# A change to a kernel

A Trainium2 kernel in Tile. Each change is traced through the code before it is run; then its result is given, and at the end why.

## The inputs

From the reference program:

~~~python
D_MODEL = 1024
BATCH = 1
SEQ = 512
DEPTH = 1
PLE_DIM = 256
ML_HEADS = 4
ML_DQK = 128
ML_DV = 256
ML_CONV = 4
ML_CHUNK = 64
SW_Q_HEADS = 16
SW_KV_HEADS = 4
SW_HEAD_DIM = 64
SW_WINDOW = 128
D_FF = 4 * D_MODEL
EPS = 1e-6
ML_QK_W = ML_HEADS * ML_DQK
ML_V_W = ML_HEADS * ML_DV
SW_Q_W = SW_Q_HEADS * SW_HEAD_DIM
SW_KV_W = SW_KV_HEADS * SW_HEAD_DIM
SPLIT_SIZES = (2 * ML_QK_W, ML_V_W, ML_V_W, 2 * ML_HEADS, SW_Q_W, SW_KV_W, SW_KV_W, D_MODEL, D_MODEL)
N_IN = sum(SPLIT_SIZES)
kernel_name = "hybrid_mlstm_swa_sink_parallel_block"
_drawn_inputs = setup_inputs
def setup_inputs(seed: int = 0) -> dict:
    key = jax.random.key(seed)
    ks = jax.random.split(key, 20)
    f32 = jnp.float32
    nrm = lambda k, shape, s: jax.random.normal(k, shape, f32) * s
    gain = lambda k, shape: 1.0 + 0.05 * jax.random.normal(k, shape, f32)
    b_if = jnp.concatenate([
        0.1 * jax.random.normal(ks[3], (DEPTH, ML_HEADS), f32),
        3.0 + 0.5 * jax.random.normal(ks[4], (DEPTH, ML_HEADS), f32),
    ], axis=-1)
    return {
        "x": jax.random.normal(ks[0], (BATCH, SEQ, D_MODEL), f32),
        "p": jax.random.normal(ks[1], (DEPTH, BATCH, SEQ, PLE_DIM), f32),
        "norm_mix_g": gain(ks[2], (DEPTH, D_MODEL)),
        "w_in": nrm(ks[5], (DEPTH, D_MODEL, N_IN), D_MODEL ** -0.5),
        "conv_qk": nrm(ks[6], (DEPTH, ML_CONV, 2 * ML_QK_W), ML_CONV ** -0.5),
        "b_if": b_if,
        "mlstm_norm_g": gain(ks[7], (DEPTH, ML_V_W)),
        "sinks": nrm(ks[8], (DEPTH, SW_Q_HEADS), 0.5),
        "w_branch_a": nrm(ks[9], (DEPTH, ML_V_W, D_MODEL), ML_V_W ** -0.5),
        "w_branch_b": nrm(ks[10], (DEPTH, SW_Q_W, D_MODEL), SW_Q_W ** -0.5),
        "w_out": nrm(ks[11], (DEPTH, D_MODEL, D_MODEL), D_MODEL ** -0.5),
        "norm_mlp_g": gain(ks[12], (DEPTH, D_MODEL)),
        "w_up": nrm(ks[13], (DEPTH, D_MODEL, D_FF), D_MODEL ** -0.5),
        "w_down": nrm(ks[14], (DEPTH, D_FF, D_MODEL), D_FF ** -0.5),
        "norm_ple_g": gain(ks[15], (DEPTH, D_MODEL)),
        "w_ple_gate": nrm(ks[16], (DEPTH, D_MODEL, D_MODEL), D_MODEL ** -0.5),
        "w_ple_proj": nrm(ks[17], (DEPTH, PLE_DIM, D_MODEL), PLE_DIM ** -0.5),
        "final_norm_g": gain(ks[18], (D_MODEL,)),
    }
def setup_inputs(seed=0):
    import zlib
    import numpy as np
    out = dict(_drawn_inputs(seed))
    spreads = {}
    factors = {'mlstm_norm_g': 3.946, 'sinks': 24.968, 'norm_ple_g': 26.211}
    for name, (base, spread) in spreads.items():
        noise = np.random.default_rng([zlib.crc32(name.encode()), seed]).standard_normal(out[name].shape)
        drawn = base * np.exp(spread * noise) if base else spread * noise
        out[name] = __import__('jax').numpy.asarray(drawn.astype(out[name].dtype))
    for name, factor in factors.items():
        out[name] = (out[name] * factor).astype(out[name].dtype)
    return out
~~~

## The kernel

This version passes the check below. Parts that the changes do not touch are left out, as marked.

~~~python
from contextlib import ExitStack
import numpy as np
import concourse.bass as bass
import concourse.tile as tile
from concourse import mybir
from concourse._compat import with_exitstack
from concourse.masks import make_identity
F32 = mybir.dt.float32
F32R = mybir.dt.float32r
AF = mybir.ActivationFunctionType
ALU = mybir.AluOpType
AX = mybir.AxisListType
P = 128
S = 512
D = 1024
NT = S // P
KT = D // P
EPS = 1e-6
# ... lines 19 to 21 left out
DFF = 4096
PLE = 256
NACT = 34
WB = 4
WRB = 4
LOOK = 2
LMB = 4
class Plan:
    def __init__(self, tc):
        self.tc, self.tasks, self.at, self.end = tc, [], {}, {}
    def add(self, engine, cost, emit, after=(), late=0.15):
        self.tasks.append((engine, cost, emit, list(after), late))
        return len(self.tasks) - 1
    def last(self, engine):
        return [i for i, t in enumerate(self.tasks) if t[0] == engine][-1:]
    def run(self):
        n = len(self.tasks)
        then = [[] for _ in range(n)]
        for i, t in enumerate(self.tasks):
            for d in t[3]:
                then[d].append(i)
        due, at = [0.0] * n, 0.0
        for i, t in enumerate(self.tasks):
            due[i] = at if t[0] == "PE" else 1e9
# ... lines 46 to 53 stand in the diff
            del ready[i]
            for ins in emit():
                self.tc.keep_in_program_order(ins)
                self.end[engine] = ins.ins
            if engine != "none":
                open_[engine] = begin + cost
# ... lines 60 to 66 stand in the diff
def block_kernel(
    ctx: ExitStack,
    tc: tile.TileContext,
    x: bass.AP,
    p: bass.AP,
    w_qkml: bass.AP,
    w_vml: bass.AP,
    w_o: bass.AP,
    w_vsif: bass.AP,
    w_qsw: bass.AP,
    w_ksw: bass.AP,
    w_ga: bass.AP,
    w_gb: bass.AP,
    w_a: bass.AP,
    w_b: bass.AP,
    w_out: bass.AP,
    w_up: bass.AP,
    w_upb: bass.AP,
    w_down: bass.AP,
    w_pg: bass.AP,
    w_pp: bass.AP,
    g_mix: bass.AP,
    g_ml: bass.AP,
    g_mlp: bass.AP,
# ... lines 91 to 96 left out
):
    nc = tc.nc
    V, A, G, T = nc.vector, nc.scalar, nc.gpsimd, nc.tensor
    def pool(stack, name, **kw):
        return stack.enter_context(tc.tile_pool(name=name, bufs=1, reuse_waits="tile", **kw))
# ... lines 102 to 107 left out
    tp_ = pool(ctx, "tk", side="right")
    c1 = pool(st_s, "c1", side="right")
    sp = pool(st_s, "sp", side="right")
    pp = pool(st_p, "pp", space=PSUM)
    n_names = [0]
    def nm(s):
        n_names[0] += 1
        return f"{s}_{n_names[0]}"
    def ps_g():
        return pp.tile([P, 512], F32, tag="g", bufs=2, name=nm("psg"))
    def ps_t():
        return pp.tile([P, 512], F32, tag="t", bufs=2, name=nm("pst"))
    def ps_a():
        return pp.tile([P, 1024], F32, tag="a", bufs=2, name=nm("psa"))
# ... lines 122 to 130 left out
    def big_hl(n):
        hl = [bp.tile([P, KT, 512], F32R, tag="big", bufs=2, name=nm(n)) for _ in range(2)]
# ... lines 133 to 137 left out
    def small(n, w, bufs=4):
        return cp.tile([P, w], F32, tag=f"{n}{w}", bufs=bufs, name=nm(n))
    def r32(t):
        return t.bitcast(F32)
    last_low = [None]
    def split(dst, src, scale=None):
        if scale is None:
            A.copy(dst[0], src)
            last_low[0] = V.tensor_sub(dst[1], src, r32(dst[0]))
        else:
            done = A.activation(dst[0], src, AF.Copy, scale=scale)
            V.scalar_tensor_tensor(dst[1], src, scale, r32(dst[0]), ALU.mult, ALU.subtract)
            return done
    def split_by_transfer(dst, src):
        A.copy(dst[0], src)
        A.activation(dst[1], src, AF.Copy, scale=-1.0)
        return nc.gpsimd.dma_start(out=r32(dst[1]), in_=src, accum_op=ALU.add)
    def load_raw(src, n):
        raw = wp.tile([P, 1024], F32, tag="wr", bufs=WRB, name=nm("wr"))
        nc.sync.dma_start(out=raw[:, :n], in_=src)
        return raw
    def load_w(src, n, dims, raw=None, cast=False):
        if raw is None:
            raw = load_raw(src, n)
# ... lines 162 to 168 left out
    def pairs(a, b):
        return [(a[0], b[0]), (a[0], b[1]), (a[1], b[0])]
    last_mm = [None]
    def chain(ps, ops, first, last, parts=False):
        for i, (l, r) in enumerate(ops):
            last_mm[0] = T.matmul(ps, l, r, start=first and i == 0, stop=last and i == len(ops) - 1, skip_group_check=parts)
    def quads(src, tags):
        t = []
        for i in range(len(tags)):
            if tags[i] == "wr":
                raw = wp.tile([P, 1024], F32, tag="wr", bufs=WRB, name=nm("wr"))
            else:
                raw = sp.tile([P, 1024], F32, tag=tags[i], bufs=LMB if tags[i] == "lm" else 2, name=nm("wq"))
# ... lines 182 to 184 left out
    def mm_T(ps, w, acts, first=True, last=True):
        ops = []
        for k in range(len(acts)):
            ops += pairs([q[:, k, :] for q in w], acts[k])
        chain(ps, ops, first, last)
    def mm_tok(ps, w, acts, m, first=True, last=True):
        ops = []
# ... lines 192 to 211 left out
    def cols(src, n, name, pool=cp):
# ... lines 213 to 224 left out
        for t, src in zip(early[k], (p, w_pp[0])):
# ... lines 226 to 249 left out
    def stir(n, bank=0):
# ... lines 251 to 268 left out
    def early_part(k):
        parts = []
        for i, t in enumerate(early[k]):
            hl = act_hl("eh")
# ... lines 273 to 283 left out
    e1, _ = early_part(1)
# ... lines 285 to 297 left out
    def norm(m):
        xn = tok_scratch("xn")
        ss = small("ss", 1)
        A.activation(xn, xt[m], AF.Square, accum_out=ss)
        rs = rstd_of(ss, D)
        for c in range(2):
            o = slice(c * 512, (c + 1) * 512)
            done = V.scalar_tensor_tensor(xn[:, o], xt[m][:, o], rs, gmix[:, o], ALU.mult, ALU.mult)
        return xn, done.ins
    turned = [None]
    def columns(m, xn):
# ... lines 309 to 316 left out
        for k in range(0, KT, n):
            dst = [t[:, k : k + n, m * P : (m + 1) * P] for t in h2]
            src = (ps if m % 2 else halves[k // 4]).rearrange("p (k c) -> p k c", k=n)
# ... lines 320 to 328 left out
        hl = [wp.tile([P, 1024], F32R, tag=t, bufs=WB, name=nm(t))[:, : n * 264] for t in ("wh", "wl")]
# ... lines 330 to 350 left out
        xn2, _ = norm(2)
# ... lines 352 to 361 left out
        ps = ps_g()
# ... lines 363 to 368 left out
    def proj_T(wd, i, bank=ps_g):
        ps = bank()
# ... lines 371 to 376 left out
        hi, lo = [r32(t[:, :, :P]) for t in h2]
# ... lines 378 to 383 left out
    A11, A12, A22 = h_part(1, 1), h_part(1, 2), h_part(2, 2)
# ... lines 385 to 393 left out
        for kh in range(2):
# ... lines 395 to 398 left out
    s1, s1h = h_sum("s1", hf_part(2, 1), hf_part(2, 2), ALU.add)
    s2, s2h = h_sum("s2", s1h, hf_part(1, 1), ALU.subtract)
    S2 = h_split(s2)
    S1 = h_split(s1)
# ... lines 403 to 408 left out
        ps = ps_t()
        mm_T(ps, load_w(w_ksw[i], KT * P, KT) if i else wk0, hT)
        both = [act_r("kk"), act_r("kk")]
# ... lines 412 to 422 left out
        ps = proj_T(w_qsw, i)
# ... lines 424 to 430 left out
    S3, S4 = [], []
    def late_sums():
        s4, _ = h_sum("s4", hf_part(1, 2), s2h, ALU.subtract)
        s3, _ = h_sum("s3", hf_part(1, 1), hf_part(2, 1), ALU.subtract)
# ... lines 435 to 437 left out
    def seven(form, prod, X, Y, Z, b, post, own_first=False, sums_late=False):
        b11, b12, b21, b22 = b
# ... lines 440 to 455 left out
        own = last_mm[0].ins
# ... lines 457 to 490 left out
        X, Y, Z = [b[:, :512], b[:, 512:]], [ps_t(), ps_t()], [ps_g(), ps_g()]
        def prod(ps, f, w, kh, first, last=False):
            for t in range(2):
                ops = []
                for k in range(2):
                    ops += pairs([h[:, t * P : (t + 1) * P] for h in f[2 * kh + k]], [h[:, k, :] for h in w])
                chain(ps[t], ops, first and kh == 0, last and kh == 1, True)
        seven(lambda r: load_w(None, 1024, 2, r), prod, X, Y, Z, [raws[2 * i : 2 * i + 2] for i in range(4)], post, own_first, sums_late)
    def post_by_tokens(done):
        keep = {}
# ... lines 501 to 518 left out
        two = lambda t: t.rearrange("p (h d) -> p h d", h=2)
# ... lines 520 to 535 left out
    def row(n):
        return c1.tile([P, 512], F32, tag="row", bufs=NH, name=nm(n))
# ... lines 538 to 556 left out
        A.activation(lf, lf, AF.Exp, scale=-1.0)
        A.activation(lf, lf, AF.Ln, bias=1.0)
# ... lines 559 to 575 left out
        A.activation(em, mst, AF.Exp, scale=-1.0)
# ... lines 577 to 593 left out
    def gate_proj(wd, beside={}):
# ... lines 595 to 601 left out
            def prod(ps, f, w, _, first, last=False):
                for t in range(2):
                    ops = []
                    for k in range(4):
                        ops += pairs([h[:, k, t * P : (t + 1) * P] for h in w], f[k])
                    chain(ps[:, t, :] if ps is X else ps[t], ops, first, last, True)
            def both(op, o, ps, *k):
                if ps is X:
                    op(o, ps, *k)
                else:
                    for t in range(2):
                        op(o[:, t, :], ps[t], *[a[:, t, :] for a in k])
# ... lines 614 to 645 left out
        ps = proj_T(w_qkml, i)
        acc = act_f("acc")
        A.activation(acc, ps, AF.Copy, scale=cw[:, i * 4 + 3 : i * 4 + 4])
# ... lines 649 to 661 left out
        k0 = max(n - 1, 0) * P
# ... lines 663 to 680 left out
        V.tensor_reduce(mx, lm3, AX.X, ALU.max, negate=True)
# ... lines 682 to 715 left out
        sums = {n: swa_sum(kp, terms[n]) for n in reversed(ns)}
# ... lines 717 to 763 left out
    def ml_decay(h):
# ... lines 765 to 774 left out
        for s in range(NT):
            for t in range(s, NT):
                src = dg if t == s else pr
# ... lines 778 to 784 left out
    def ml_scores(h):
        two, one = ps_a(), ps_t()
        psc = [two[:, :512], two[:, 512:896], one[:, :256], one[:, 256:]]
        q, k = qk[h], qk[4 + h]
        for s in range(NT):
            n0 = min(s, 2) * P
            ops = pairs([t[:, s * P : (s + 1) * P] for t in k], [t[:, n0:] for t in q])
# ... lines 792 to 794 left out
        hl = []
# ... lines 796 to 801 left out
    def ml_out(h):
# ... lines 803 to 805 left out
        for half in (1, 0):
            pn = ps_a().rearrange("p (n c) -> p n c", n=2)
            for t in (2 * half, 2 * half + 1):
                for s in range(t + 1):
                    hi, lo = [q[:, (t - s) * P : (t - s + 1) * P] for q in wT[s]]
# ... lines 811 to 835 left out
    t2 = [None] * 8
    def branch_b(i):
        ps = ps_g()
        mm_T(ps, load_w(w_b[i], KT * P, KT, cast=True), yb)
        t2[i] = act_f("gb")
        V.tensor_mul(t2[i], ps, gate_of(gbd, i))
    def ya_of(h):
        both = ps_a() if h % 2 else None
# ... lines 844 to 860 left out
        for _ in range(1 if h else 2):
# ... lines 862 to 881 left out
    def merge(i):
        ps = ps_t() if i == KT - 1 else ps_g()
# ... lines 884 to 887 left out
        if i % 2 == 0:
            t = act_r("mg")
            own = [t[:, :256], t[:, 256:]]
            split(own, sg[:, 256:])
            F11.append(own)
        else:
            own = act_hl("mg")
# ... lines 895 to 898 left out
    def merge_sums(even, odd):
# ... lines 900 to 906 left out
        def parts(two, src):
            hl = act_hl("ms")
# ... lines 909 to 913 left out
    xk = [tk("xk")[:, :D] for _ in range(NT)]
# ... lines 915 to 919 left out
                t = wp.tile([P, 1024], F32, tag="wr", bufs=WRB, name=nm("wr"))
# ... lines 921 to 943 left out
    def ps_g():
        return pp.tile([P, 512], F32, tag="g", bufs=2, name=nm("psg"))
    def columns_of(dst, k, g):
        ps = pair()[:, 0, :]
# ... lines 948 to 950 left out
    def two_columns_of(dst, k, g):
        ps = pair()
        for c in range(2):
            for m in range(NT):
                T.transpose(ps[:, c, m * P : (m + 1) * P], xk[m][:, (k + c) * P : (k + c + 1) * P], ident)
        return [split(dst[k + c], ps[:, c, :], g[:, k + c : k + c + 1]) for c in range(2)][1]
    def up_w(f):
        return load_w(w_up[f], KT * P, KT)
    x1b = [t.rearrange("p k c -> p (k c)") for t in big_hl("x1")[0]]
    X1 = [[t[:, j * 1792 : (j + 1) * 1792] for t in x1b] for j in range(2)]
    def x1_of(k):
        return [t[:, k % 2 * 512 : (k % 2 + 1) * 512] for t in X1[k // 2]]
    def out_proj():
        b11, b12, b21, b22 = b_out
        X = [ps_g(), ps_g()]
        Y, Z = [[t[:, 0, :], t[:, 1, :]] for t in (pair(), pair())]
        def form(raw):
            return load_w(None, 1024, 2, raw)
        def half(ps, f, w, kh, first, last):
            for t in range(2):
                ops = []
                for k in range(2):
                    ops += pairs([h[:, t * P : (t + 1) * P] for h in f[2 * kh + k]], [h[:, k, :] for h in w])
                chain(ps[t], ops, first and kh == 0, last and kh == 1, True)
        def prod(ps, f, b, first, last):
            for kh in range(2):
                half(ps, f, form(b[kh]), kh, first, last)
        def part_of(r, c, t):
            return xk[t + (2 if r == 1 else 0)][:, (c - 1) * 512 : c * 512]
        def acc(ps, r, c):
            for t in range(2):
                o = part_of(r, c, t)
                V.tensor_add(o, ps[t], o)
        prod(X, F11, b11, True, False)
        q1 = [act_f("q1") for _ in range(2)]
        for t in range(2):
            copied = A.copy(q1[t], X[t])
        with tc.issue_after(copied.ins):
            later()
        for r, c in ((2, 1), (2, 2), (1, 2)):
            for t in range(2):
                nc.gpsimd.dma_start(out=part_of(r, c, t), in_=q1[t], accum_op=ALU.add)
        for kh in range(2):
            V.tensor_add(b11[kh], b12[kh], b11[kh])
        prod(X, F12, b21, False, True)
        acc(X, 1, 1)
        with tc.issue_after(last_mm[0].ins):
            prod(Z, G2, b11, True, False)
        acc(Z, 2, 1)
        prod(Y, G3, b12, True, False)
        acc(Y, 2, 2)
        for kh in range(2):
            V.tensor_sub(b21[kh], b21[kh], b11[kh])
            V.tensor_sub(b11[kh], b22[kh], b11[kh])
        prod(Z, G1, b11, False, False)
        acc(Z, 2, 2)
        prod(Y, F22, b21, False, True)
        acc(Y, 2, 1)
        half(Z, G4, form(b22[0]), 0, False, False)
        two_columns_of([x1_of(k) for k in range(4)], 0, gmlp)
# ... lines 1011 to 1027 stand in the diff
    st_m, st_n = ExitStack(), ExitStack()
    np_ = pool(st_n, "np")
# ... lines 1030 to 1071 stand in the diff
    def load_raw_to(t, src):
        nc.sync.dma_start(out=t, in_=src)
        return t
    def wr():
        return wp.tile([P, 1024], F32, tag="wr", bufs=WRB, name=nm("wr"))
    def new_uf():
# ... lines 1078 to 1125 stand in the diff
        parts = []
        def high():
            parts.extend(wp.tile([P, 1024], F32R, tag=t, bufs=WB, name=nm(t)) for t in ("wh", "wl"))
            return [A.copy(parts[0], slots[user])]
        def low():
            return [V.tensor_sub(parts[1], slots[user], r32(parts[0]))]
        free = [forms[-WB]["use"]] if len(forms) >= WB else []
        h = plan.add("ACT", HI, high, deps + free + [w["hi"] for w in forms[-1:]])
        lo = plan.add("DVE", LO, low, [h] + free)
# ... lines 1135 to 1146 stand in the diff
    def sca(cost, op, deps):
        return plan.add("ACT", cost, lambda: [op()], deps)
    done_with = {}
# ... lines 1150 to 1155 stand in the diff
        tag = "wr" if i % 2 == 0 else "wd"
        name = [(i, n) for n in ("b11", "b21", "b12", "b22")]
        l11, l21, l12, l22 = [load(tag, w_upb[4 * i - 8 + n], u) for u, n in zip(name, (0, 2, 1, 3))]
        b11, b21, b12, b22 = name
        keep = {}
        def half(ps):
            return ps[:, :, :256]
        def two(t):
            return t.rearrange("p (a b) -> p a b", a=2)
        def fs():
            return keep["fs"]
        def begin():
            keep["fs"], hl = F(), new_uf()
            uf_of[i] = hl
        def prod(ps, b, user, deps, first, last, more=([], [])):
            w = form(user, 4, deps)
            def side(t):
                def emit(got):
                    ops = []
                    for j in range(4):
                        ops += pairs([h[:, j, t * P : (t + 1) * P] for h in got], x1_block(j, b))
# ... lines 1177 to 1193 stand in the diff
            else:
                read = dep = [vec(0.61, lambda: V.tensor_add(two(keep[k]), half(ps), two(keep[k])), dep)]
                dep = [sca(0.55, lambda: A.activation(keep[k], keep[k], AF.Relu), dep)]
            made = sca(0.55, lambda: A.activation(flat(fs()[:, slot : slot + 1]), keep[k], AF.Square), dep + done_with.get("F", []))
            done_with[k] = [made]
            return read, made
        def part(b, dep):
            o = {A11: 1, A22: 2, A12: 3}[b]
            return split_tasks(
                lambda: [t[:, b * 512 : (b + 1) * 512] for t in uf_of[i]], lambda: flat(fs()[:, o : o + 1]), 512, [dep]
# ... lines 1204 to 1211 stand in the diff
        t4 = vec(LO, lambda: V.tensor_sub(slots[b21], slots[b21], slots[b11]), [t2, w2["lo"]])
        t1 = vec(LO, lambda: V.tensor_sub(slots[b11], slots[b22], slots[b11]), [t4, w6["lo"]])
        read, c11 = result(1, Y, [w2["use"], k1, begun_set], "k1")
        done_with[id(Y)] = read
        a11 = part(A11, c11)
        w5 = prod(Z, S1, b11, [t1], True, False, (done_with.get(id(Z), []), []))
        k2 = kept("k2", X, w6["use"], done_with.get("k2", []))
        w7 = prod(X, S3, b12, [t3], False, False, ([k2], []))
        k5 = kept("k5", Z, w5["use"], done_with.get("k5", []))
        w3 = prod(Z, S4, b22, [l22], False, True, ([k5], []))
        read, c22 = result(2, X, [w7["use"], k5], "k5")
        a22 = part(A22, c22)
        w4 = prod(X, A22, b21, [t4], False, True, (read, []))
        read, c12 = result(3, Z, [w3["use"], k2], "k2")
        done_with[id(Z)] = read
# ... lines 1227 to 1237 stand in the diff
            slots["last", l] = [w["lo"]]
        slots["last", l22].append(t1)
        ready[i] = {A11: a11, A12: a12, A22: a22, S1: last, S2: last, S3: last, S4: last}
    G1_ = []
    uf_of = {}
    def down(q, ready):
        names = ("b11", "b21", "b12", "b22")
        src = {
            (n, kh): ("wr" if i < 2 else "wd", w_down[q * 8 + 4 * kh + (0, 2, 1, 3)[i]], (q, n, kh, "d"))
            for i, n in enumerate(names)
            for kh in range(2)
        }
        ld = {k: load(*v) for k, v in src.items()}
        raw = lambda n, kh: slots[q, n, kh, "d"]
        X, Y, Z = role
        Gb = G1_
        if q == 3:
            Y = Gb
        def prod(ps, a, user, kh, deps, first, last, more=([], [])):
            w = form((q, user, kh, "d"), 2, deps)
            def side(t):
                def emit(got):
                    ops = []
                    for k in range(2):
                        o = a * 512 + k * 256 + t * P
# ... lines 1263 to 1269 stand in the diff
        def acc(ps, toks, n, deps):
            def one(t):
# ... lines 1272 to 1311 stand in the diff
    def ple_rows():
        ep = scratch[0]
        t = load_raw(p, 1024)
# ... lines 1315 to 1326 stand in the diff
        down(q, ready)
    plan.run()
    for engine in ("SP", "ACT"):
        ctx.enter_context(tc.issue_after(plan.end[engine]))
    st_m.close()
    scratch = [pool(st_n, "ep")]
    pT = ple_rows()
    wp1 = load_w(w_pp[1], 2 * 512, 2)
    st_n.close()
    tp = pool(ctx, "tp")
    pe = [tp.tile([P, D], F32, name=nm("pe")) for _ in range(NT)]
    gfin = tp.tile([P, D], F32, name="gfin")
    nc.sync.dma_start(out=gfin, in_=g_fin.broadcast_to([P, D]))
    glast = tp.tile([P, D], F32, name="glast")
    for m in range(NT):
        nc.gpsimd.dma_start(out=pe[m][:, :512], in_=ped[:, m, :])
    def ple(m):
        ps = ps_g()
        mm_tok(ps, wp1, pT, m)
        return A.copy(pe[m][:, 512:], ps)
    x2b, x2 = big_hl("x2")
    turned_2 = []
    for k in range(0, KT, 2):
        evicted = two_columns_of(x2, k, gple)
        turned_2.append(evicted.ins)
# ... lines 1352 to 1355 left out
    fs = cp.tile([P, NT, 4], F32, name="fs")
    with tc.issue_after(evicted.ins):
        for m in range(NT):
            junk = tp.tile([P, D], F32, tag="junk", bufs=1, name=nm("junk"))
            ss = small("ss", 1)
            A.activation(junk, xk[m], AF.Square, accum_out=ss)
            rk.append(rstd_of(ss, D))
    def tmp(n):
        return tp.tile([P, 512], F32, tag="tmp", bufs=8, name=nm(n))
    def gate(m, c, n, ps, s=None):
        sg = tmp("sgp")
        A.activation(sg[:, :n], ps, AF.Sigmoid, scale=rk[m])
        if m == NT - 1 and s is not None:
            tc.keep_in_program_order(nc.scalar.preload_act_table_set("sqrt_and_others"))
        pr = tmp("prod")[:, :n]
        V.tensor_mul(pr, sg[:, :n], pe[m][:, c : c + n])
        part = xk[m][:, c : c + n]
        V.tensor_add(part, part, pr)
        if s is None:
            A.activation(sg[:, :n], part, AF.Square, accum_out=fs[:, m, c // 256 : c // 256 + 1])
            return None
        ss = one("fss")
        V.tensor_tensor_reduce(sg[:, :n], part, part, 1.0, s, ALU.mult, ALU.add, ss)
        return ss
    def one(n):
        return tp.tile([P, 1], F32, tag=n, bufs=4, name=nm(n))
    def inv_sqrt(ss):
        bits, y, t = one("bits"), one("iy"), one("it")
        I = mybir.dt.int32
        V.tensor_scalar(bits.bitcast(I), ss.bitcast(I), 1, None, ALU.logical_shift_right)
        V.tensor_scalar(y.bitcast(I), bits.bitcast(I), -1.0, float(0x5F3759DF), ALU.mult, ALU.add)
        for three in (3.0, 12.0, 768.0):
            V.tensor_scalar(t, y, y, ss, ALU.mult, ALU.mult)
            V.tensor_scalar(y, t, three, y, ALU.subtract, ALU.mult)
        return y
    def final(m, ss):
        if m < NT - 1:
            rs = inv_sqrt(ss)
        else:
            rs = one("frs")
            sd = one("fsd")
            A.activation(sd, ss, AF.Sqrt, scale=2.0**-26)
            V.reciprocal(rs, sd)
        A.activation(zs[m], zs[m], AF.Copy, scale=rs)
        (nc.sync if m < NT - 1 else nc.scalar).dma_start(out=out[m * P : (m + 1) * P, :512], in_=zs[m])
        o = xk[m][:, 512:]
        V.scalar_tensor_tensor(o, o, rs, g_of(m)[:, 512:], ALU.mult, ALU.mult)
# ... lines 1403 to 1405 left out
    for c in range(4):
        with tc.issue_after(turned_2[c]) if c else ExitStack():
            w = load_w(w_pg[c], 2 * 512, 2)
        if c == 2:
            with tc.issue_after(last_low[0].ins):
                V.tensor_scalar_mul(glast, gfin, D**0.5 / 8192)
                V.tensor_scalar_mul(gfin, gfin, -(D**0.5) / 8192)
        for m in range(NT):
            mm_tok(pv[m], w, x2[2 * c : 2 * c + 2], m, first=c == 0, last=c == 3)
# ... lines 1415 to 1417 left out
    for m in range(NT):
        gate(m, 0, 512, pv[m])
        zs.append(tp.tile([P, 512], F32, name=nm("z")))
        V.tensor_mul(zs[m], xk[m][:, :512], g_of(m)[:, :512])
    wg = [load_w(w_pg[4 + c], 2 * 512, 2) for c in range(4)]
    for m in range(NT):
        for o, n in ((0, 512),) if m == 0 else ((0, 256), (256, 256)):
            ps = ps_g()[:, :n]
            for c in range(4):
                mm_tok(ps, [q[:, :, o : o + n] for q in wg[c]], x2[2 * c : 2 * c + 2], m, first=c == 0, last=c == 3)
            if m and o == 0:
                gate(m, 512, n, ps)
            if o == 0:
                s = one("fse")
                V.tensor_scalar(s, fs[:, m, :1], fs[:, m, 2:3] if m else 0.0, D * EPS, ALU.add, ALU.add)
            if m == 0 or o:
                final(m, gate(m, 512 + o, n, ps, s))
_ORDER = [
    "x", "p", "w_qkml", "w_vml", "w_o", "w_vsif", "w_qsw", "w_ksw", "w_ga", "w_gb", "w_a", "w_b", "w_out",
    "w_up", "w_upb", "w_down", "w_pg", "w_pp", "g_mix", "g_ml", "g_mlp", "g_ple", "g_fin", "conv", "b_if", "sinks",
]
def _t_form(w, kt=KT):
    k, n = w.shape
    c = k // (kt * P)
    return w.reshape(c, kt, P, n // P, P).transpose(3, 0, 2, 1, 4).reshape(n // P * c, P, kt * P)
def _tok_form(w, kt, width):
    k, n = w.shape
    c = k // (kt * P)
    return w.reshape(c, kt, P, n // width, width).transpose(3, 0, 2, 1, 4).reshape(n // width * c, P, kt * width)
# ... lines 1447 to 1453 stand in the diff
    return _quarters(w).reshape(2, 4, P, 1024).transpose(1, 0, 2, 3).reshape(8, P, 1024)
def _heads(w):
    k = w.shape[0]
    return w.reshape(k, 2, 2, 4, 64).transpose(0, 1, 3, 2, 4).reshape(k, 1024)
def _columns(g):
    return g.reshape(-1, P).T
def _layout(i):
    w = i["w_in"][0]
    down = i["w_down"][0]
    return {
        "x": i["x"][0],
        "p": i["p"][0, 0].T.reshape(2, P, S).transpose(1, 0, 2).reshape(P, 2 * S),
        "w_qkml": _t_form(w[:, 0:1024]),
        "w_vml": _by_quarter(w[:, 1024:2048]),
        "w_o": _by_quarter(w[:, 2048:3072]),
        "w_vsif": _tok_form(np.concatenate([w[:, 4360:4616], w[:, 3072:3080]], axis=1), KT, 264)[0],
        "w_qsw": _t_form(_heads(w[:, 3080:4104])),
        "w_ksw": _t_form(w[:, 4104:4360]),
        "w_ga": _halves(w[:, 4616:5640]),
        "w_gb": _halves(w[:, 5640:6664]),
        "w_a": _t_form(i["w_branch_a"][0]),
        "w_b": _t_form(_heads(i["w_branch_b"][0].T).T),
        "w_out": _by_quarter(i["w_out"][0]),
        "w_up": _t_form(i["w_up"][0][:, :1024]),
        "w_upb": _by_set(i["w_up"][0][:, 1024:]),
        "w_down": np.concatenate([_quarters(down[q * 1024 : (q + 1) * 1024]) for q in range(4)], axis=0),
# ... lines 1480 to 1486 left out
        "conv": i["conv_qk"][0].reshape(4, KT, P).transpose(2, 1, 0).reshape(P, KT * 4),
# ... lines 1488 to 1490 left out
def kernel(**inputs):
# ... lines 1492 to 1497 left out
    for name in _ORDER:
        a = np.ascontiguousarray(laid[name])
        arrays[f"in_{name}"] = a
        args.append(nc.dram_tensor(f"in_{name}", a.shape, mybir.dt.from_np(a.dtype), kind="ExternalInput").ap())
    args.append(nc.dram_tensor("out_0", (S, D), F32, kind="ExternalOutput").ap())
# ... lines 1503 to 1505 left out
    return r.results[0]["out_0"].reshape(1, S, D)
~~~

## The check

Each version is built for the chip and then run in the instruction-level simulator with its race detector on. The run must end, and the outputs must be finite and agree with the reference within bounds. A version can fail by a data race, a semaphore race, a deadlock, NaN or inf, wrong values, a read of memory that it has not written, or a refusal by the build. The simulator fills memory that was never written with NaN and refuses most reads of bytes that still belong to an earlier tile. Tile gives a tile its slot at its first write; tiles of one tag take their slots in the order in which the code first writes them, while other ready work may be reordered; a deadlock over slots is found when the kernel is built.

## Change 1, to the kernel above

~~~diff
--- before.py
+++ after.py
@@ -46,8 +46,9 @@
             at += t[1] if t[0] == "PE" else 0
         for i in reversed(range(n)):
             t = self.tasks[i]
-            due[i] = min([due[i]] + [due[j] - t[1] - t[4] for j in then[i]])
-        open_, wait, ready = {}, [len(t[3]) for t in self.tasks], {i: 0.0 for i, t in enumerate(self.tasks) if not t[3]}
+            if t[0] != "PE":
+                due[i] = min([due[i]] + [due[j] - t[1] - t[4] for j in then[i]])
+        open_, wait, ready = {"SP": -20.0, "POOL": -20.0}, [len(t[3]) for t in self.tasks], {i: -20.0 if t[0] == "SP" else 0.0 for i, t in enumerate(self.tasks) if not t[3]}
         while ready:
             begin, _, i = min((max(ready[i], open_.get(self.tasks[i][0], 0.0)), due[i], i) for i in ready)
             engine, cost, emit, _, late = self.tasks[i]
@@ -60,7 +61,7 @@
             for j in then[i]:
                 wait[j] -= 1
                 end = begin + cost + (late if self.tasks[j][0] != engine else 0)
-                self.at[j] = max(self.at.get(j, 0.0), end)
+                self.at[j] = max(self.at.get(j, -20.0), end)
                 if not wait[j]:
                     ready[j] = self.at[j]
 @with_exitstack
@@ -1011,17 +1012,15 @@
         two_columns_of([x1_of(k) for k in range(4)], 2, gmlp)
         half(Z, G4, form(b22[1]), 1, False, True)
         acc(Z, 1, 2)
+    def up_part(ps, w, k):
+        chain(ps, sum((pairs([q[:, c, :] for q in w], x1[c]) for c in range(k, k + 4)), []), k == 0, k == 4, True)
     def begin_up():
         ps, w = [ps_g(), ps_g()], [up_w(0), up_w(1)]
-        def part(f, k):
-            mm_T(ps[f], [q[:, k : k + 4, :] for q in w[f]], x1[k : k + 4], k == 0, k == 4)
-        part(0, 0)
+        up_part(ps[0], w[0], 0)
         two_columns_of(x1, 4, gmlp)
         two_columns_of(x1, 6, gmlp)
-        part(1, 0)
-        part(0, 4)
-        part(1, 4)
-        return ps
+        up_part(ps[1], w[1], 0)
+        return ps, w
     out_proj()
     st_s.close()
     st_a.close()
@@ -1030,42 +1029,13 @@
     mp = pool(st_m, "mp")
     X1 += [[np_.tile([P, 1792], F32R, tag="x1", bufs=4, name=nm("x1")) for _ in range(2)] for _ in range(2)]
     x1 = [x1_of(k) for k in range(KT)]
-    begun = begin_up()
+    begun, begun_w = begin_up()
     def F():
         return mp.tile([P, 4, 2, 256], F32, tag="F", bufs=1, name=nm("F"))
-    kts = [0]
-    def kt(n):
-        kts[0] += 1
-        return np_.tile([P, 512], F32, tag=("k0", "k1", "k2", "k5")[kts[0] % 4], bufs=1, name=nm(n))
     def wd():
         return np_.tile([P, 1024], F32, tag="wd", bufs=4, name=nm("wd"))
     A11, A22, A12, S3, S2, S1, S4 = range(7)
     r2 = cp.tile([P, NT], F32, name="r2")
-    def squares():
-        for m in range(NT):
-            junk = wd()
-            ss = small("ss", 1)
-            A.activation(junk, xk[m], AF.Square, accum_out=ss)
-            V.tensor_scalar(ss, ss, 1.0 / D, EPS, ALU.mult, ALU.add)
-            V.reciprocal(r2[:, m : m + 1], ss)
-    def sums(s21, s11, s22, s12, s4=None):
-        V.tensor_add(s22, s21, s22)
-        V.tensor_sub(s21, s11, s21)
-        V.tensor_sub(s11, s22, s11)
-        V.tensor_sub(s12 if s4 is None else s4, s12, s11)
-    x1_s4 = []
-    def x1_sums():
-        s4 = wd()
-        for j in range(4):
-            t = wd()
-            hi, lo = [r32(q[:, :1024]) for q in X1[j]]
-            V.tensor_add(t, hi, lo)
-            x1_s4.append(s4[:, j * 256 : (j + 1) * 256])
-            sums(*[t[:, i * 256 : (i + 1) * 256] for i in range(4)], x1_s4[j])
-            split([q[:, 1024:] for q in X1[j]], t[:, :768])
-    def x1_last_sum():
-        for j in range(4):
-            split([q[:, :256] for q in X1[j]], x1_s4[j])
     def x1_block(j, b):
         o = {S4: 0, A11: 1, A22: 2, A12: 3, S3: 4, S2: 5, S1: 6}[b] * 256
         return [q[:, o : o + 256] for q in X1[j]]
@@ -1078,48 +1048,21 @@
         return [np_.tile([P, 7 * 512], F32R, tag="uf", bufs=4, name=nm("uf")) for _ in range(2)]
     def flat(t):
         return t.rearrange("p a b c -> p (a b c)")
-    def own_parts(hl, fs, b, n=1):
-        o = {A11: 1, A22: 2, A12: 3}[b]
-        split([t[:, b * 512 : (b + n) * 512] for t in hl], flat(fs[:, o : o + n]))
-    def sum_parts(hl, fs):
-        sums(*[flat(fs[:, i : i + 1]) for i in range(4)])
-        split([t[:, 3 * 512 :] for t in hl], flat(fs))
-    def up_first(uf):
-        for f in range(8):
-            if f < 2:
-                ps = begun[f]
-            else:
-                ps = ps_g()
-                mm_T(ps, up_w(f), x1)
-            a = kt("rt")
-            A.activation(a, ps, AF.Relu)
-            if f % 4 == 0:
-                fs, hl = F(), new_uf()
-                uf.append(hl)
-            two = lambda t: t.rearrange("p (a b) -> p a b", a=2)
-            done = A.activation(fs[:, 2 * (f % 2) : 2 * (f % 2) + 2, f % 4 // 2, :], two(a), AF.Square)
-            if f == 2:
-                with tc.issue_after(done.ins):
-                    squares()
-                    x1_sums()
-            if f % 4 == 2:
-                own_parts(hl, fs, A11)
-            if f % 4 == 3:
-                own_parts(hl, fs, A22, 2)
-                sum_parts(hl, fs)
-        x1_last_sum()
     role = [pair() for _ in range(3)]
     plan = Plan(tc)
     LO, HI, HALF_UP, HALF_DOWN = 1.15, 0.98, 1.45, 1.37
     forms, ring, slots = [], {"wr": [], "wd": []}, {}
+    def ring_free(tag):
+        old = ring[tag]
+        return old[-1:] + (slots["last", old[-4]] if len(old) > 3 else [])
+    def add_to(t, src, user):
+        return plan.add("POOL", 1.2, lambda: [nc.gpsimd.dma_start(out=slots[user], in_=src, accum_op=ALU.add)], [t], 5.0)
     def load(tag, src, user):
         def go():
             slots[user] = (wr if tag == "wr" else wd)()
             return [nc.sync.dma_start(out=slots[user], in_=src)]
-        old = ring[tag]
-        after = old[-1:] + (slots["last", old[-4]] if len(old) > 3 else [])
-        t = plan.add("SP", 1.3, go, after, 2.5)
-        old.append(t)
+        t = plan.add("SP", 1.3, go, ring_free(tag), 2.5)
+        ring[tag].append(t)
         slots["last", t] = []
         return t
     def form(user, dims, deps):
@@ -1135,12 +1078,12 @@
         w = {"hi": h, "lo": lo, "get": lambda: [q.rearrange("p (k c) -> p k c", k=dims) for q in parts]}
         forms.append(w)
         return w
+    def products(ops_of):
+        for ps, ops, first, last in ops_of:
+            for j, (l, r) in enumerate(ops):
+                yield T.matmul(ps, l, r, start=first and j == 0, stop=last and j == len(ops) - 1, skip_group_check=True)
     def on_pe(w, cost, emit, deps):
-        def go():
-            for ps, ops, first, last in emit(w["get"]()):
-                for j, (l, r) in enumerate(ops):
-                    yield T.matmul(ps, l, r, start=first and j == 0, stop=last and j == len(ops) - 1, skip_group_check=True)
-        w["use"] = plan.add("PE", cost, go, [w["lo"]] + deps + plan.last("PE"))
+        w["use"] = plan.add("PE", cost, lambda: products(emit(w["get"]())), [w["lo"]] + deps + plan.last("PE"))
         return w["use"]
     def vec(cost, op, deps):
         return plan.add("DVE", cost, lambda: [op()], deps)
@@ -1150,6 +1093,113 @@
     def split_tasks(dst, src, n, deps):
         h = sca(n / 512 * 0.48 + 0.05, lambda: A.copy(dst()[0], src()), deps)
         return vec(n / 512 * 0.54 + 0.06, lambda: V.tensor_sub(dst()[1], src(), r32(dst()[0])), [h])
+    def k_tile(k):
+        return np_.tile([P, 512], F32, tag=k, bufs=1, name=nm(k))
+    def held(tag, release=()):
+        ring[tag].append(plan.add("none", 0, lambda: [], ring_free(tag)))
+        slots["last", ring[tag][-1]] = list(release)
+        return ring[tag][-1]
+    def feature_sums(fs, c21, a11, a22, a12):
+        row = lambda o: flat(fs()[:, o : o + 1])
+        s1 = vec(0.61, lambda: V.tensor_sub(row(2), row(2), row(0)), [c21, a22])
+        s3 = vec(0.61, lambda: V.tensor_sub(row(0), row(0), row(1)), [s1])
+        s2 = vec(0.61, lambda: V.tensor_add(row(1), row(2), row(1)), [s3, a11])
+        return vec(0.61, lambda: V.tensor_sub(row(3), row(3), row(1)), [s2, a12])
+    def x1_tasks():
+        made = []
+        s4 = {}
+        for j in range(4):
+            t = {}
+            got = held("wd")
+            def add(j=j, t=t):
+                t[0] = wd()
+                hi, lo = [r32(q[:, :1024]) for q in X1[j]]
+                return V.tensor_add(t[0], hi, lo)
+            at = lambda i, t=t: t[0][:, i * 256 : (i + 1) * 256]
+            v = vec(LO, add, [got])
+            v = vec(0.335, lambda at=at: V.tensor_sub(at(2), at(2), at(0)), [v])
+            v = vec(0.335, lambda at=at: V.tensor_sub(at(0), at(0), at(1)), [v])
+            v = vec(0.335, lambda at=at: V.tensor_add(at(1), at(2), at(1)), [v])
+            free = vec(0.335, lambda at=at, j=j: V.tensor_sub(s4_of(j), at(3), at(1)), [v])
+            v = split_tasks(lambda j=j: [q[:, 1024:] for q in X1[j]], lambda t=t: t[0][:, :768], 768, [v])
+            slots["last", got] = [v, free]
+            made.append((v, free))
+        got = held("wd")
+        junk, ss = {}, [{} for _ in range(NT)]
+        v = got
+        for m in range(NT):
+            def square(m=m):
+                if not m:
+                    junk[0] = wd()
+                ss[m][0] = small("ss", 1)
+                return A.activation(junk[0], xk[m], AF.Square, accum_out=ss[m][0])
+            v = sca(1.05, square, [v])
+            u = vec(0.2, lambda m=m: V.tensor_scalar(ss[m][0], ss[m][0], 1.0 / D, EPS, ALU.mult, ALU.add), [v])
+            done_with["r2", m] = [vec(0.2, lambda m=m: V.reciprocal(r2[:, m : m + 1], ss[m][0]), [u])]
+        slots["last", got] = [v]
+        return made
+    x1_k = {}
+    def s4_of(j):
+        k = ("k2", "k5")[j // 2]
+        if k not in x1_k:
+            x1_k[k] = k_tile(k)
+        return x1_k[k][:, j % 2 * 256 : (j % 2 + 1) * 256]
+    def up_first(sums):
+        use, free, bank, tiles = [], [], {}, {}
+        for f in range(8):
+            i = f // 4
+            fs = lambda i=i: tiles[i]
+            if f % 4 == 0:
+                def begin(i=i):
+                    tiles[i] = F()
+                    uf_of[i] = new_uf()
+                    return []
+                begun_set = plan.add("none", 0, begin, done_with.get("F", []))
+            bank[f] = begun[f] if f < 2 else None
+            if f < 2:
+                ops = [(begun[f], sum((pairs([q[:, k, :] for q in begun_w[f]], x1[k]) for k in range(4, 8)), []), False, True)]
+                use.append(plan.add("PE", 2.72, lambda ops=ops: products(ops), plan.last("PE")))
+                forms.append({"hi": begun_set, "use": use[-1]})
+            else:
+                def emit(got, f=f):
+                    bank[f] = ps_g()
+                    return [(bank[f], sum((pairs([q[:, k, :] for q in got], x1[k]) for k in range(KT)), []), True, True)]
+                user = ("f", f)
+                l = load("wr", w_up[f], user)
+                w = form(user, KT, [l])
+                slots["last", l] = [w["lo"]]
+                use.append(on_pe(w, 5.45, emit, free[f - 2]))
+            keep = {}
+            k = ("k0", "k1")[f % 2]
+            def relu(f=f, k=k, keep=keep):
+                keep[0] = k_tile(k)
+                return A.activation(keep[0], bank[f], AF.Relu)
+            def square(f=f, keep=keep, fs=fs):
+                two = keep[0].rearrange("p (a b) -> p a b", a=2)
+                return A.activation(fs()[:, 2 * (f % 2) : 2 * (f % 2) + 2, f % 4 // 2, :], two, AF.Square)
+            v = sca(0.55, relu, [use[-1]] + done_with.get(k, []))
+            free.append([v])
+            v = sca(0.55, square, [v, begun_set])
+            done_with[k] = [v]
+            part = lambda o, n, i=i, fs=fs: split_tasks(
+                lambda: [t[:, (o - 1) * 512 : (o - 1 + n) * 512] for t in uf_of[i]], lambda: flat(fs()[:, o : o + n]), n * 512, [v]
+            )
+            if f % 4 == 2:
+                a11 = part(1, 1)
+            if f % 4 == 3:
+                a22 = part(2, 2)
+                v = feature_sums(fs, v, a11, a22, a22)
+                last = split_tasks(lambda i=i: [t[:, 3 * 512 :] for t in uf_of[i]], lambda fs=fs: flat(fs()), 2048, [v])
+                done_with["F"] = [last]
+                ready[i] = {A11: a11, A12: a22, A22: a22, S1: last, S2: last, S3: last, S4: last}
+        done_with[id(G1_)] = free[7]
+        x1_ready[A11] = x1_ready[A12] = x1_ready[A22] = []
+        x1_ready[S1] = x1_ready[S2] = x1_ready[S3] = [m for m, _ in sums]
+        x1_ready[S4] = [
+            split_tasks(lambda j=j: [q[:, :256] for q in X1[j]], lambda j=j: s4_of(j), 256, [use[-1], sums[j][1]])
+            for j in range(4)
+        ]
+        done_with["k2"], done_with["k5"] = x1_ready[S4][:2], x1_ready[S4][2:]
     def up_set(i, ready):
         X, Y, Z = role
         role[:] = [Y, Z, X]
@@ -1177,17 +1227,17 @@
                     return [(half(ps)[:, t, :], ops, first, last)]
                 return emit
             for t in range(2):
-                on_pe(w, HALF_UP, side(t), more[t])
+                on_pe(w, HALF_UP, side(t), more[t] + x1_ready[b])
             return w
         def kept(k, ps, dep, free):
             def op():
-                keep[k] = np_.tile([P, 512], F32, tag=k, bufs=1, name=nm(k))
+                keep[k] = k_tile(k)
                 return A.copy(two(keep[k]), half(ps))
             return sca(0.53, op, [dep] + free)
         def result(slot, ps, dep, k=None):
             if k is None:
                 def relu():
-                    keep["k0"] = np_.tile([P, 512], F32, tag="k0", bufs=1, name=nm("k0"))
+                    keep["k0"] = k_tile("k0")
                     return A.activation(two(keep["k0"]), half(ps), AF.Relu)
                 k, dep = "k0", [sca(0.53, relu, dep + done_with.get("k0", []))]
                 read = dep
@@ -1204,8 +1254,8 @@
             )
         begun_set = plan.add("none", 0, lambda: begin() or [], done_with.get("F", []) + done_with.get(("uf", i), []))
         w1 = prod(X, A11, b11, [l11], True, False, (done_with.get(id(X), []), []))
-        t3 = vec(LO, lambda: V.tensor_sub(slots[b12], slots[b22], slots[b12]), [l12, l22])
-        t2 = vec(LO, lambda: V.tensor_add(slots[b11], slots[b12], slots[b11]), [t3, w1["lo"]])
+        t3 = add_to(l12, w_upb[4 * i - 8 + 3], b12)
+        t2 = vec(LO, lambda: V.tensor_sub(slots[b11], slots[b12], slots[b11]), [t3, w1["lo"]])
         w2 = prod(Y, A12, b21, [l21], True, True, (done_with.get(id(Y), []), []))
         k1 = kept("k1", X, w1["use"], done_with.get("k1", []))
         w6 = prod(X, S2, b11, [t2], False, False, ([k1], []))
@@ -1227,11 +1277,7 @@
         a12 = part(A12, c12)
         read, c21 = result(0, X, [w4["use"]])
         done_with[id(X)] = read
-        row = lambda o: flat(fs()[:, o : o + 1])
-        s1 = vec(0.61, lambda: V.tensor_add(row(2), row(0), row(2)), [c21, a22])
-        s3 = vec(0.61, lambda: V.tensor_sub(row(0), row(1), row(0)), [s1])
-        s2 = vec(0.61, lambda: V.tensor_sub(row(1), row(2), row(1)), [s3, a11])
-        s4 = vec(0.61, lambda: V.tensor_sub(row(3), row(3), row(1)), [s2, a12])
+        s4 = feature_sums(fs, c21, a11, a22, a12)
         last = split_tasks(lambda: [t[:, 3 * 512 :] for t in uf_of[i]], lambda: flat(fs()), 2048, [s4])
         done_with["F"] = [last]
         for l, w in ((l11, w5), (l21, w4), (l12, w7), (l22, w3)):
@@ -1263,7 +1309,7 @@
                         ops += pairs([h[:, o : o + P] for h in uf_of[2 * q + kh]], [h[:, k, :] for h in got])
                     return [(ps[t] if ps is Gb else ps[:, t, :], ops, first and kh == 0, last and kh == 1)]
                 return emit
-            own = [ready[2 * q + kh][a]] if ready else []
+            own = [ready[2 * q + kh][a]]
             return w, [on_pe(w, HALF_DOWN, side(t), more[t] + own) for t in range(2)]
         def target(toks, n, t):
             return xk[2 * toks + t][:, n * 512 : (n + 1) * 512], r2[:, 2 * toks + t : 2 * toks + t + 1]
@@ -1272,40 +1318,46 @@
                 def op():
                     o, f = target(toks, n, t)
                     return V.scalar_tensor_tensor(o, ps[t] if ps is Gb else ps[:, t, :], f, o, ALU.mult, ALU.add)
-                return vec(0.66, op, [deps[t]])
+                return vec(0.66, op, [deps[t]] + done_with["r2", 2 * toks + t])
             a = [one(t) for t in range(2)]
             done_with[id(ps)] = a
             return [[t] for t in a]
+        def half(ps, a, user, kh, dep, first, last, more=None):
+            m = more or [done_with.get(id(ps), [])] * 2
+            return prod(ps, a, user, kh, [dep], first, last, m if kh == 0 else ([], []))
         def both(ps, a, user, deps, first, last, more=None):
-            ws, us = [], None
-            for kh in range(2):
-                m = more or [done_with.get(id(ps), [])] * 2
-                w, us = prod(ps, a, user, kh, deps[kh], first, last, m if kh == 0 else ([], []))
-                ws.append(w)
-            return ws, us
+            (w0, _), (w1, u) = [half(ps, a, user, kh, deps[kh], first, last, more) for kh in range(2)]
+            return [w0, w1], u
         n2 = range(2)
         sub = lambda o, a, b: lambda: V.tensor_sub(raw(*o), raw(*a), raw(*b))
-        w1, u1 = both(Gb, A11, "b11", [[ld["b11", kh]] for kh in n2], q == 0, False)
-        more = acc(Gb, 1, 0, u1) if q == 3 else None
-        t3 = [vec(LO, sub(("b12", kh), ("b22", kh), ("b12", kh)), [ld["b12", kh], ld["b22", kh]]) for kh in n2]
-        add = lambda kh: lambda: V.tensor_add(raw("b11", kh), raw("b12", kh), raw("b11", kh))
-        t2 = [vec(LO, add(kh), [t3[kh], w1[kh]["lo"]]) for kh in n2]
-        w2, u2 = both(X, A12, "b21", [[ld["b21", kh]] for kh in n2], True, True)
+        w1, w2, w6, w5, t1, t2, t3, t4 = [[None] * 2 for _ in range(8)]
+        more = None
+        for kh in range(2):
+            if not q:
+                w2[kh], u2 = half(X, A12, "b21", kh, ld["b21", kh], True, True)
+            w1[kh], u1 = half(Gb, A11, "b11", kh, ld["b11", kh], q == 0, False)
+            t3[kh] = add_to(ld["b12", kh], w_down[q * 8 + 4 * kh + 3], (q, "b12", kh, "d"))
+            t2[kh] = vec(LO, sub(("b11", kh), ("b12", kh), ("b11", kh)), [t3[kh], w1[kh]["lo"]])
+            if q == 3 and kh == 1:
+                more = acc(Gb, 1, 0, u1)
+            if q:
+                w2[kh], u2 = half(X, A12, "b21", kh, ld["b21", kh], True, True)
         acc(X, 1, 0, u2)
-        w6, u6 = both(Y, S2, "b11", [[t2[kh]] for kh in n2], q < 3, False, more)
-        t4 = [vec(LO, sub(("b21", kh), ("b21", kh), ("b11", kh)), [t2[kh], w2[kh]["lo"]]) for kh in n2]
-        t1 = [vec(LO, sub(("b11", kh), ("b22", kh), ("b11", kh)), [t4[kh], w6[kh]["lo"]]) for kh in n2]
+        for kh in range(2):
+            w6[kh], u6 = half(Y, S2, "b11", kh, t2[kh], q < 3, False, more)
+            t4[kh] = vec(LO, sub(("b21", kh), ("b21", kh), ("b11", kh)), [t2[kh], w2[kh]["lo"]])
+            t1[kh] = vec(LO, sub(("b11", kh), ("b22", kh), ("b11", kh)), [t4[kh], w6[kh]["lo"]])
+            w5[kh], u5 = half(Z, S1, "b11", kh, t1[kh], True, False)
         y1 = acc(Y, 1, 1, u6)
-        w7, u7 = both(Y, S3, "b12", [[t3[kh]] for kh in n2], False, False, y1)
+        z1 = acc(Z, 0, 1, u5)
+        w7, u7 = both(Y, S3, "b12", t3, False, False, y1)
         y2 = acc(Y, 0, 1, u7)
-        w5, u5 = both(Z, S1, "b11", [[t1[kh]] for kh in n2], True, False)
-        z1 = acc(Z, 0, 1, u5)
-        w4, u4 = both(Y, A22, "b21", [[t4[kh]] for kh in n2], False, True, y2)
+        w3, u3 = both(Z, S4, "b22", [ld["b22", kh] for kh in n2], False, True, z1)
+        acc(Z, 1, 1, u3)
+        w4, u4 = both(Y, A22, "b21", t4, False, True, y2)
         acc(Y, 0, 0, u4)
-        w3, u3 = both(Z, S4, "b22", [[ld["b22", kh]] for kh in n2], False, True, z1)
-        acc(Z, 1, 1, u3)
         for kh in n2:
-            done_with["uf", 2 * q + 2 + kh] = [w3[kh]["use"]]
+            done_with["uf", 2 * q + 2 + kh] = [w4[kh]["use"]]
         for n, w in (("b11", w5), ("b21", w4), ("b12", w7), ("b22", w3)):
             for kh in n2:
                 slots["last", ld[n, kh]] = [w[kh]["lo"]] + ([t1[kh]] if n == "b22" else [])
@@ -1315,12 +1367,11 @@
         pT = [ep.tile([P, 1024], F32R, name=nm("pT")) for _ in range(2)]
         split(pT, t)
         return [[q[:, k * 512 : (k + 1) * 512] for q in pT] for k in range(2)]
-    first = []
-    up_first(first)
-    uf_of.update(enumerate(first))
-    G1_.extend([ps_g(), ps_g()])
-    down(0, None)
-    ready = {}
+    ready, x1_ready = {}, {}
+    up_first(x1_tasks())
+    banks = plan.add("none", 0, lambda: G1_.extend([ps_g(), ps_g()]) or [], done_with[id(G1_)])
+    done_with[id(G1_)] = [banks]
+    down(0, ready)
     for q in range(1, 4):
         up_set(2 * q, ready)
         up_set(2 * q + 1, ready)
@@ -1447,7 +1498,7 @@
 def _halves(w):
     return w.reshape(4, 2, P, 2, 2, 256).transpose(4, 1, 3, 2, 0, 5).reshape(8, P, 1024)
 def _by_set(w):
-    return w.reshape(4, 2, P, 3, 2, 2, 2, P).transpose(3, 4, 1, 6, 2, 0, 5, 7).reshape(24, P, 1024)
+    return w.reshape(4, 2, P, 6, 2, 2, P).transpose(3, 1, 5, 2, 0, 4, 6).reshape(24, P, 1024)
 def _quarters(w):
     return w.reshape(2, 2, 2, P, 2, 512).transpose(0, 2, 4, 3, 1, 5).reshape(8, P, 1024)
 def _by_quarter(w):
~~~

### Trace

1. The hunks, in order.
 - `Plan.run`: PE due dates are fixed, SP and POOL clocks open at -20, and `self.at` defaults to -20.
 - `begin_up`: only k 0..3 of f=0 and f=1 stay; it returns `ps, w`.
 - Helpers `kt`, `squares`, `sums`, `x1_sums`, `own_parts`, `sum_parts` and the old `up_first` go.
 - `ring_free`, `add_to` (a gpsimd accumulating DMA) and `products` are added.
 - `k_tile`, `held`, `feature_sums`, `x1_tasks`, `s4_of` and a planned `up_first` are added (tags wd, k0, k1, k2, k5, F, uf, g).
 - `up_set` and `down`: t3 is made by DMA, signs change, `x1_ready` and `r2` deps appear, the order in `down` changes.
 - `G1_` is allocated by a plan task; `_by_set` gets a new reshape.

2. `_by_set`. The old column split is (3, 2, 2, 2, P), put out as q, a, row half, c, p, j, b, P. The new split is (6, 2, 2, P), put out as set, row half, c, p, j, b, P. Set equals 2q+a, so the array is byte-identical. Index n = 2·(row half)+c: 0 is b11, 1 is b12, 2 is b21, 3 is b22. `add_to(l12, w_upb[4 * i - 8 + 3], b12)` therefore adds b22 to b12. In `down`, `w_down[q * 8 + 4 * kh + 3]` is likewise what the load of `b22` takes (`(0, 2, 1, 3)[i]` at i=3).

3. Do the new signs still give a product? Rows of fs are 0=A21, 1=A11, 2=A22, 3=A12. The new sums are S1=A22-A21, S3=A21-A11, S2=S1+A11, S4=A12-S2. On weights T3=B12+B22, T2=T3-B11, T4=B21-T2, T1=B22-T2=B11-B12.
 - C12 = P1+P6+P5+P3. A11: B11+T2-B22=B12. A22: T2+T1-B22=0. A21: -T2-T1+B22=0. A12: B22. Right.
 - C22 = P1+P6+P7+P5. A11: B11+T2-T3=0. A22: T2+T1=B22. A21: -T2+T3-T1=B12. Right.
 - C21 = P1+P6+P7+P4. A11: 0. A21: T3-T2=B11. A22: T2+T4=B21. Right.
 - C11 = P1+P2, unchanged.
 `x1_tasks` uses the same four formulas on `at(0..3)`, and the split of `[:, :768]` lands S3, S2, S1 at 1024, matching `x1_block` offsets 4, 5, 6. Signs agree in all three places.

4. The accumulating DMA. Destination is an fp32 SBUF tile, source an fp32 DRAM block of 128x1024, issued from GpSimd. The Trainium skill's DMA page ties accumulate to SWDGE, so the engine is legal, and warns that an accumulate must not overlap another access of the same bytes. The load into `slots[b12]` is a plan dep (`[t]`), so it is emitted first; Tile derives the wait from that order. The readers t2 and the w7 form both depend on t3. The next use of the slot waits for w7's `lo`. Could t2 come after that? Form highs are chained by `w["hi"] for w in forms[-1:]`; w7 follows w5, w5 needs t1, t1 needs t4, t4 needs t2. Closed, in `up_set` and `down` alike.

5. Does emission keep dependency order with negative times? A task enters `ready` only when `wait[j]` is zero, so every dep has been emitted. SP loads for f=2.. begin at -20, -18.7, ...; ACT and PE still start at `open_.get(..., 0.0)`. All deps have smaller indices, so the plan has no cycle. Each semaphore wait for a plan dependency then points back to an earlier emitted instruction.

6. PSUM tag g, two banks. f=0 and f=1 hold both. f=2's `ps_g()` is called inside `emit` with dep `free[0]`, the relu of f=0; f=7 has `free[5]`. `G1_` comes after `free[7]` only. Is relu 6 earlier? Its product precedes product 7 and its k0 dep is the square of f=4; relu 7 waits for a product 5.45 later. Should G1's write even be emitted first, tile() alone takes no slot, and ACT's relu 6 needs nothing from that write. By the costs, relu 6 begins when product 6 ends (or when k0 is free), well before relu 7, so the release comes first.

7. Accumulation of f=0 and f=1. `up_part(..., 0)` starts the group with k==0 true and stop false; the plan's ops carry `False, True` over k 4..7. Bits set by the first half make the second half add. The two tiles are separate banks and transposes go to `pair()` tiles.

8. wh/wl forms. `begun_w` uses two of four slots and is entered in `forms` with `hi` and `use`. f=2 and f=3 see fewer than four entries and take slots whose older users were already emitted by `out_proj`. f=4 waits for `forms[-4]["use"]`, the product of f=0, the last reader of `begun_w[0]`. Counts match.

9. Raw rings. wr: loads f=2..5 follow tiles whose readers are emitted; f=6 waits for f=2's `lo`, set just after `form`. `down(0)`'s four wr loads point at f=4..7. wd: five holders (four x1, one junk), then four loads pointing at holders 1, 2, 3 and junk. Can late materialising break this? Holder n needs holder n-4 released, so at most four are live in any emission order. With slots taken from the free pool, no wait looks forward.

10. x1 S4. `s4_of` puts j=0,1 in k2 and j=2,3 in k5. The write to block 0 of X1 depends on `use[-1]`, product f=7, which is last to read A21 as k tiles, and on `sums[j][1]`. The earlier add that reads block 0 precedes both. `done_with["k2"], done_with["k5"]` hold the splits, so `kept` cannot retake the tags early. S1..S3 products wait through `x1_ready[b]`.

11. Closures in the new loops. `add`, `at`, `square`, `relu`, `emit` and `part` bind j, t, m, f, i, fs by default arguments. `bank[f]` and `tiles[i]` are dictionaries filled before the reader's task. `free.append([v])` runs before v becomes the square. No late binding is found.

12. F and uf. After f=2 rows 0 and 1 are complete, so `part(1, 1)` reads whole data; after f=3 `part(2, 2)` writes uf columns 512..1536, A22 and A12. `feature_sums` overwrites row 1 after a11, row 2 after a22, row 3 after a12. The next F waits for `last`. Four uf slots cover sets 0 and 1; set 2 waits for `w4[0]["use"]`, and w4 is now the last PE phase of `down`, so no later product reads that uf.

13. `down`, reordered. q=0 does w2 then w1 in each kh; others w1 then w2. X and Gb are separate banks, and start needs `first and kh == 0`. Y: w6, acc (1,1), w7, acc (0,1), w4, acc (0,0). Z: w5, acc (0,1), w3, acc (1,1), with w3 after `z1`. Are targets right? (1,1) gets P6+P5+P3, (0,1) P6+P7+P5, (0,0) P6+P7+P4; q=3 adds P1 through Gb, whose acc is made after w1[1] and passed to w6 as `more`. Each acc now waits for `done_with["r2", m]`, so xk is squared before it is changed.

14. Space: no tag gains buffers or width; `kt`'s four tags are reused by `k_tile`. Removed helpers have no printed caller left.

15. Weighing: the riskiest new access is the accumulate into b12, closed by `[t]` in `add_to` and by the form chain. The sign set is exact by step 3, and slot reuse closes by steps 6 to 12. What stays open is how the builder takes this emission order for G1's banks; nothing printed breaks it. The forecast is a pass.

Verdict before the run: it passes the check (chance of passing: 86 in 100).

### Result

The version passed the check. It also gave the right result on a Trainium2 chip.

## Why change 1 passed

A near version read memory that it had not written, or went out of bounds:

~~~text
RuntimeError: Attempt to read data for sbuf tensor uf_883_4989 (id: 751) accessed memory that's potentially conflicting with
  - mg_792_4479 (line 129, id: 674)
~~~

From that version to this one:

~~~diff
--- before.py
+++ after.py
@@ -1183,5 +1183,5 @@
             done_with[k] = [v]
             part = lambda o, n, i=i, fs=fs: split_tasks(
-                lambda: [t[:, o * 512 : (o + n) * 512] for t in uf_of[i]], lambda: flat(fs()[:, o : o + n]), n * 512, [v]
+                lambda: [t[:, (o - 1) * 512 : (o - 1 + n) * 512] for t in uf_of[i]], lambda: flat(fs()[:, o : o + n]), n * 512, [v]
             )
             if f % 4 == 2:
~~~

The easiest place to break was the destination column of the feature splits. Rows of `fs` and blocks of `uf` are numbered differently: A11 is row 1 but block 0, A22 row 2 but block 1, A12 row 3 but block 2. Row 0 (A21) has no block of its own. The passing line `t[:, (o - 1) * 512 : (o - 1 + n) * 512]` subtracts one. `part(1, 1)` therefore fills columns 0..511, `part(2, 2)` fills 512..1535, and the sums go to `3 * 512` onward, so all 3584 columns of `7 * 512` are written.

The near version's `o * 512` puts A11 at 512..1023 and rows 2 and 3 at 1024..2047. Columns 0..511 of that set's tiles are then never written, yet `o = a * 512 + k * 256 + t * P` with `A11` as 0 reads exactly them in `down`. The message fits: a read of a `uf` tile meets bytes that still belong to an `mg` tile. It does not name the reading instruction; the A11 product of `down` is the likely one. The deciding rule is the check's, shown in the message: the simulator refuses most reads of a tile that reach bytes it has not written and that still belong to an earlier tile.

The trace in hindsight. The forecast was right. Step 12 decided it: "`part(2, 2)` writes uf columns 512..1536, A22 and A12" recounts correctly, and it names the offset that the near version got wrong. It gave no columns for `part(1, 1)`; they are 0..511, the block the near version left unwritten. Steps 3 and 13 also recount: the signs give all four quadrants, and each accumulator reaches its right target. Step 6's doubt over the order in which the `G1_` banks are taken was closed by estimated costs, and step 15 left it open to the builder; the build and run settle it for this schedule. Step 8's older `wh`/`wl` users, and step 9's older `wr` readers, stand partly in lines left out.

To carry over. When a split task is rewritten so that source rows and destination blocks are numbered differently, compute the destination columns of every call and check that together they cover each block that a later product indexes.
